# A change to a kernel

A Trainium2 kernel in raw Bass. Each change is traced through the code before it is run; then its result is given, and at the end why.

## The inputs

From the reference program:

~~~python
D_MODEL = 2048
BATCH = 1
SEQ = 256
DEPTH = 1
D_MIX = D_MODEL
SSD_WIDTH = D_MIX // 2
ATT_WIDTH = D_MIX - SSD_WIDTH
SSD_HEAD_DIM = 64
SSD_HEADS = SSD_WIDTH // SSD_HEAD_DIM
SSD_GROUPS = 2
SSD_STATE = 128
SSD_CHUNK = 128
CONV_WIDTH = 4
CONV_CH = SSD_WIDTH + 2 * SSD_GROUPS * SSD_STATE
ATT_HEAD_DIM = 64
ATT_HEADS = ATT_WIDTH // ATT_HEAD_DIM
ATT_KV_HEADS = 4
ATT_GROUP = ATT_HEADS // ATT_KV_HEADS
KV_WIDTH = ATT_KV_HEADS * ATT_HEAD_DIM
CMP_BLOCK = 32
CMP_STRIDE = 16
CMP_HIDDEN = 256
SEL_BLOCK = 64
N_SELECT = 16
WINDOW = 512
Q_BLOCK = 128
N_BRANCH = 3
ROPE_THETA = 500000.0
ROPE_DIM = ATT_HEAD_DIM // 4
D_FF = -((-8 * D_MODEL) // (3 * 256)) * 256
NORM_EPS = 1e-6
NEG_INF = -1e30
FORCE_SCORE = 1e4
IN_WIDTHS = (SSD_WIDTH, CONV_CH, SSD_HEADS, ATT_WIDTH, KV_WIDTH, KV_WIDTH, KV_WIDTH, KV_WIDTH, KV_WIDTH, KV_WIDTH, ATT_HEADS * N_BRANCH)
D_IN = sum(IN_WIDTHS)
D_MIX_2 = D_MODEL
D_FOX = D_MIX_2 // 2
D_HGRN = D_MIX_2 - D_FOX
FOX_HEADS = 8
def setup_inputs(seed=0):
    out = dict(first_inputs(seed))
    for name, value in second_inputs(seed + 1).items():
        if name != "x":
            out[name + "_2"] = value
    return out
def setup_inputs(seed=0):
    import zlib
    import numpy as np
    out = dict(_drawn_inputs(seed))
    spreads = {}
    factors = {'conv_b': 2.723,
     'cmp_pe_k': 8.0,
     'g_mix_pre_2': 2.698,
     'g_hgrn_out_2': 34.892,
     'g_mix_post_2': 32.732,
     'g_ffn_pre_2': 41.439,
     'conv_b_2': 40.329,
     'g_ffn_post_2': 187.303,
     'g_ple_in_2': 189.705,
     'g_ple_post_2': 200.0}
    for name, (base, spread) in spreads.items():
        noise = np.random.default_rng([zlib.crc32(name.encode()), seed]).standard_normal(out[name].shape)
        drawn = base * np.exp(spread * noise) if base else spread * noise
        out[name] = jnp.asarray(drawn.astype(out[name].dtype))
    for name, factor in factors.items():
        out[name] = (out[name] * factor).astype(out[name].dtype)
    return out
~~~

## The kernel

This version passes the check below. Parts that the changes do not touch are left out, as marked.

~~~python
from contextlib import ExitStack
import numpy as np
import concourse.bass as bass
from concourse import mybir
F32 = mybir.dt.float32
F32R = mybir.dt.float32r
U8 = mybir.dt.uint8
ALU = mybir.AluOpType
ACT = mybir.ActivationFunctionType
AX = mybir.AxisListType
ds = bass.ds
P = 128
TOK = 256
NT = TOK // P
D = 2048
KT = D // P
# ... lines 17 to 36 left out
FF = 5632
FKT = FF // P
# ... lines 39 to 46 left out
CW = 512
SK = 2
RING = 4
NFF = FF // CW
# ... lines 51 to 56 left out
V_ATTN, V_FFN, V_GMIX, V_GFFN, V_GPLE, V_SSD, V_CB = 0, 16, 32, 48, 64, 80, 88
# ... lines 58 to 94 left out
CONV_TILES = [11, 10, 9, 8, 7, 6, 5, 4, 3, 2, 1, 0]
# ... lines 96 to 101 left out
def plan():
# ... lines 103 to 116 left out
    out, chunk, step = {}, 0, 0
    for name, chunks, kt in table:
# ... lines 119 to 124 left out
def two_blocks(nc, a, upto=99):
    G, WIDTH = plan()
    NSTEP = len(WIDTH)
    ctx = ExitStack()
    with ctx:
        def at(name, shape, dt, offset):
            size = int(np.prod(shape[1:])) * (1 if dt == U8 else 4)
            assert offset % 32 == 0 and offset + size <= nc.sbuf_usable_end, (name, offset + size)
            return nc.alloc_sbuf_tensor_at(name, shape, dt, offset=offset)
        STEP_B = SK * CW * 4
        o_ring = (nc.sbuf_base + 511) // 512 * 512
        raw = at("raw", [P, RING, SK * CW], F32, o_ring)
        whi = at("whi", [P, RING, SK * CW], F32R, o_ring + RING * STEP_B)
        wlo = at("wlo", [P, RING, SK * CW], F32R, o_ring + 2 * RING * STEP_B)
        o_h = o_ring + 3 * RING * STEP_B
        H = at("H", [P, NT, D], F32, o_h)
# ... lines 141 to 146 stand in the diff
        JQ = at("JQ", [P, NT, CW], F32, o_a + NT * D * 4 + 4096)
        o_c = o_a + 2 * KT * TOK * 4
        C = at("C", [P, C_N], F32, o_c)
        o_c += (C_N * 4 + 31) // 32 * 32
        MK = at("MK", [P, len(LEVELS) * P], U8, o_c)
        o_c += len(LEVELS) * P
        VT = at("VT", [P, V_N], F32, o_c)
# ... lines 154 to 160 left out
        SM = at("SM", [P, 16], F32, o_c)
# ... lines 162 to 167 left out
        o_gp = (o_c + 511) // 512 * 512
        o_b = o_gp + D * 4
# ... lines 170 to 230 left out
        def in1_home(c):
            return in1_homes[c]
        GATES = ZW[:, :, O_GATE - O_KW:O_GATE - O_KW + 3 * NH]
        DTS = ZX[:, :, CONV1:CONV1 + SSD_H]
        NM, SUM = AT[:, 96:160], AT[:, 160:224]
        FH = at("FH", [P, FKT, TOK], F32R, o_b)
# ... lines 237 to 245 stand in the diff
        SQ = Z2[:, :, O2_HF:O2_HF + W2]
        KB = Z2[:, :, O2_HG:O2_HG + W2]
        LG = [Z2[:, :, O2_V:O2_V + W2], Z2[:, :, O2_HG:O2_HG + W2]]
        o_y = (o_b + NT * D_IN2 * 4 + 511) // 512 * 512
        HQ = at("HQ", [P, NT, W2], F32, o_y)
        HKT = at("HKT", [P, NT, W2], F32, o_y + 8192)
# ... lines 252 to 255 left out
        OHG = at("OHG", [P, 8, TOK], F32R, o_a)
        OLG = at("OLG", [P, 8, TOK], F32R, o_a + 8192)
# ... lines 258 to 268 left out
        pg = ctx.enter_context(nc.psum_tensor("pg", [P, 4, CW], F32))
        pt = ctx.enter_context(nc.psum_tensor("pt", [P, 4, CW], F32))
        def sem(name):
            return ctx.enter_context(nc.semaphore(name))
        raw_landed = [sem(f"raw_landed{i}") for i in range(RING)]
        hi_ready, lo_ready, step_used = sem("hi_ready"), sem("lo_ready"), sem("step_used")
        chunk_out = [sem("chunk_out0"), sem("chunk_out1")]
# ... lines 276 to 282 left out
        ss1, root, rstd_ready = sem("ss1"), sem("root"), sem("rstd_ready")
# ... lines 284 to 302 left out
        yd_sum, st_sum, st_ready, yo_sum, z_silu, ys_ready = (
            sem("yd_sum"), sem("st_sum"), sem("st_ready"), sem("yo_sum"), sem("z_silu"), sem("ys_ready"))
        xt_out = sem("xt_out")
        q_turned, q_out, cs_sum, cs_ready, cs_exp = sem("q_turned"), sem("q_out"), sem("cs_sum"), sem("cs_ready"), sem("cs_exp")
        pc_ready, pc_turned, pct_ready, s_scaled = sem("pc_ready"), sem("pc_turned"), sem("pct_ready"), sem("s_scaled")
        gates, roped, k_turned, k_out = sem("gates"), sem("roped"), sem("k_turned"), sem("k_out")
# ... lines 309 to 316 stand in the diff
        fp_turned, fp_out, fo_sum, fo_out = sem("fp_turned"), sem("fp_out"), sem("fo_sum"), sem("fo_out")
        hg_ln, hg_sig, hg_lf = sem("hg_ln"), sem("hg_sig"), sem("hg_lf")
        hc_sum, hc_out, hq_turned, hq_out, hk_turned, hk_out = (
            sem("hc_sum"), sem("hc_out"), sem("hq_turned"), sem("hq_out"), sem("hk_turned"), sem("hk_out"))
        lv_diff, lv_exp, lv_mul, lv_sum = sem("lv_diff"), sem("lv_exp"), sem("lv_mul"), sem("lv_sum")
# ... lines 322 to 325 left out
        ident = C[:, C_ID:C_ID + P]
# ... lines 327 to 330 left out
        def in1_bank(c, t):
            return pg[:, (2 * c + t) % 3, :]
        misc = pg[:, 3, :]
# ... lines 334 to 339 left out
        def bc(ap, *shape):
            return ap.to_broadcast([P, *shape])
        def chunks_read(eng, n):
            for t in range(NT):
                eng.wait_ge(chunk_out[t], n)
# ... lines 345 to 357 left out
        def _(sp):
# ... lines 359 to 365 left out
            def chunk(w, c0, width, j0, j1, s, d):
                for j in range(j0, j1):
                    n = s + j
                    if n >= RING:
                        sp.wait_ge(lo_ready, n - RING + 1 + d)
                    src = a[w][0, j * SK * P:(j + 1) * SK * P, ds(c0, width)].rearrange("(k p) n -> p k n", p=P)
                    dst = raw[:, n % RING, 0:SK * width].rearrange("p (k n) -> p k n", k=SK)
                    load(dst, src, raw_landed[n % RING])
# ... lines 374 to 413 left out
        def _(pool):
# ... lines 415 to 434 left out
            def load_w1(w, dst, i, step):
                pool.wait_ge(step_used, step)
# ... lines 437 to 445 left out
            def rope(z):
                for t in range(NT):
# ... lines 448 to 458 left out
                    pool.tensor_tensor(x2, RK[:, 2], RK[:, 3], ALU.add).then_inc(k_rot, 1)
                    rot[0] += 1
                    pool.wait_ge(k_rot, rot[0])
            if upto >= 2:
# ... lines 463 to 471 left out
                pool.wait_ge(step_used, 22)
# ... lines 473 to 490 left out
                pool.wait_ge(step_used, 60)
                load(PIN[:], a["p_2"][0, 0].rearrange("(t p) d -> p t d", p=P), p_landed)
            if upto >= 10:
                pool.wait_ge(f_lo, NFF)
                load(GP[:], a["final_norm_w"].partition_broadcast(P), gain_landed)
                pool.wait_ge(step_used, G["down1"]["end"])
# ... lines 497 to 499 left out
            if upto >= 18:
                pool.wait_ge(f_lo, 2 * NFF)
# ... lines 502 to 505 left out
        def _(act):
            A = nc.scalar.activation
            chain = [0]
            no = lambda *_: None
# ... lines 510 to 514 left out
            def split(n, d=0, w=None):
# ... lines 516 to 518 left out
                act.wait_ge(raw_landed[n % RING], 16 * (n // RING + 1) + d * (16 // RING))
                if n >= RING:
                    act.wait_ge(step_used, n - RING + 1 + d)
                A(whi[:, n % RING, 0:w], raw[:, n % RING, 0:w], ACT.Copy).then_inc(hi_ready, 1)
# ... lines 523 to 542 left out
            def evac_copy(dst, g, scale=1.0):
                def f(c, dc, used):
                    b = 2 * ((g["C"] + c) % 2)
                    w = g["chunks"][c][2]
                    if c == 0 and isinstance(dc, int) and g["C"] in norms:
                        act.wait_ge(rstd_ready, norms[g["C"]])
# ... lines 549 to 585 left out
            def prep(p, cols, hi, c, kt0=0):
                for g in (2 * c, 2 * c + 1):
                    act.wait_ge(turned, quarters(p) + g + 1)
                    src = pt[:, g % 4, :].rearrange("p (k n) -> p k n", k=2)
                    for k in range(2):
                        kt = 2 * g + k
# ... lines 592 to 597 left out
            def silu(k0, k1):
                act.wait_ge(cv_sum, 12 - k0)
                A(XC[:, k0:k1, :], XC[:, k0:k1, :], ACT.Silu).then_inc(cv_act, 1)
            def conv_tap(i):
                kt = CONV_TILES[i]
                act.wait_ge(cv_turned, i + 1)
                act.wait_ge(vec_ready, 4)
                A(XC[:, kt, :], conv_place(i), ACT.Identity, bias=VT[:, V_CB + kt:V_CB + kt + 1],
                  scale=VT[:, V_CW + 3 * CK1 + kt:V_CW + 3 * CK1 + kt + 1]).then_inc(cv_first, 1)
            def z_gate(i):
                chunks_read(act, Z_IN + i)
                z = ZZ[:, :, i * CW:(i + 1) * CW]
                A(z, z, ACT.Silu).then_inc(z_silu, 1)
            def x_back(i):
# ... lines 612 to 615 left out
                A(XT[:, :, (1 - i) * CW:(2 - i) * CW], pt[:, 0:2, :], ACT.Copy).then_inc(xt_out, 1)
            def dt_exps():
                act.wait_ge(dt_u, 1)
                A(SD[:, 2:4, :], SD[:, 2:4, :], ACT.Exp, scale=-1.0).then_inc(dt_exp, 1)
# ... lines 620 to 642 left out
            def states():
                act.wait_ge(st_sum, 1)
                A(STA[:], pt[:, 2:4, :], ACT.Copy).then_inc(st_ready, 1)
            def hid_silu():
                act.wait_ge(hid_sum, 1)
                A(HT_[0:60, :], pt[0:60, 0, :], ACT.Silu).then_inc(hid_act, 1)
            def hid_out():
                act.wait_ge(hid_turned, 1)
                hid = pt[:, 1, 0:256].rearrange("p (b c) -> p b c", c=64)
                A(HK[:], hid[:, 0:2, 0:60], ACT.Copy).then_inc(hid_act, 1)
# ... lines 653 to 664 left out
            def q_copy(n):
# ... lines 666 to 671 left out
                A(dst, src, ACT.Copy).then_inc(q_out, 1)
            def k_copy(b):
                act.wait_ge(k_turned, b + 1)
                A(KTT[:, b], pt[:, 2:4, :].rearrange("p b (c n) -> p (b c) n", n=TOK), ACT.Copy).then_inc(k_out, 1)
# ... lines 676 to 682 left out
            def pc_copy(n):
                act.wait_ge(pc_turned, n + 1)
                if n == 0:
                    act.wait_ge(consts_set, 3)
                    A(PCT[:, 0].rearrange("p t k n -> p (t k n)"), pt[:, 2, :], ACT.Copy).then_inc(pct_ready, 1)
                else:
                    A(PCT[:, 1, n - 1].rearrange("p k n -> p (k n)"), misc[:, 0:TOK], ACT.Copy).then_inc(pct_ready, 1)
# ... lines 690 to 697 left out
            def p_copy(v, kb):
# ... lines 699 to 701 left out
                A(PT[:, v % 2, kb], bank4(2), ACT.Copy).then_inc(p_out, 1)
            def o_high(v):
                b, t, kv = UNITS[v]
                act.wait_ge(o_sum, v + 1)
                A(OHA[:, 2 * kv:2 * kv + 2, t * P:(t + 1) * P], pt[:, 3, 0:TOK].rearrange("p (x n) -> p x n", x=2), ACT.Copy).then_inc(o_hi, 1)
# ... lines 707 to 792 left out
            def ffn(g, hooks, between):
                N, S_ = g["N"], g["S"]
                def pair(c, d, between={}):
                    for h in range(4):
                        hooks[h](c, d)
                        for j in range(4):
                            between.get(4 * h + j, no)()
                            split(N + c * 16 + 4 * (h + 1) + j, d * 16, CW)
                pair(0, 0, between)
                with act.Fori(0, NFF - 1) as i:
                    pair(1, i)
            def down(g, hooks, evac, between={}):
                N, S_, n = g["N"], g["S"], len(g["chunks"])
                for c in range(n):
                    for j in range(S_):
                        if c == 0 and j % 4 == 0 and j // 4 < len(hooks):
                            hooks[j // 4]()
                        between.get((c, j), no)()
                        split(N + c * S_ + RING + j)
                    evac(c, 0, N + (c + 1) * S_)
            F1, F2 = G["ffn1"], G["ffn2"]
            def f1_hi(c, d):
                act.wait_ge(f_turned, c + d)
                A(FH[:, ds((d + c - 1) * 4, 4), :], pt[:, 0:2, :].rearrange("p b (c n) -> p (b c) n", n=TOK), ACT.Copy)\
                    .then_inc(f_hi, 1)
            def f1_silu(c, d):
                b = 2 * (F1["C"] % 2)
                act.wait_ge(step_used, F1["N"] + 16 * c + 8 + d * 16)
                if c:
                    chunks_read(act, F1["C"] + 2 * c + d * 2)
                else:
                    act.wait_ge(rstd_ready, 3)
# ... lines 825 to 860 stand in the diff
                act.wait_ge(fq_turned, 1)
                A(QF[:], pt[:].rearrange("p b (c n) -> p (b c) n", n=TOK), ACT.Copy).then_inc(fq_out, 1)
            def fox_log():
                act.wait_ge(lf_ready, 1)
                A(SF_[:, 16:32], SF_[:, 16:32], ACT.Exp, scale=-1.0).then_inc(lf_exp, 1)
                act.wait_ge(lf_exp, 1)
                A(SF_[:, 16:32], SF_[:, 16:32], ACT.Ln, bias=1.0).then_inc(lf_ln, 1)
            def fox_sums():
                act.wait_ge(fc_sum, 1)
                A(CB[:], pt[:].rearrange("p b (c n) -> p (b c) n", n=TOK), ACT.Copy, scale=-1.0).then_inc(fc_out, 1)
            def fox(u):
                if u < 8:
                    nk = P * (1 + FOX_UNITS[u][0])
                    act.wait_ge(fs_max, u + 1)
                    for j in range(2):
                        x = SF[:, u % 2, j, 0:nk]
                        ins = A(x, x, ACT.Exp, bias=SF_[:, 64 + 2 * u + j:65 + 2 * u + j], scale=1.0,
                                accum_out=SF_[:, 80 + 2 * u + j:81 + 2 * u + j])
                    ins.then_inc(fs_exp, 1)
                if 1 <= u < 9:
# ... lines 881 to 884 left out
                    A(PF[:, (u - 1) % 2, :, 0:t + 1, :],
                      bank4(2).rearrange("p (j k) n -> p j k n", j=2)[:, :, 0:t + 1, :], ACT.Copy).then_inc(fp_out, 1)
# ... lines 887 to 889 left out
            def hgrn_sig():
                chunks_read(act, G["in2"]["C"] + HF_IN)
                A(KB, f, ACT.Sigmoid, scale=-1.0).then_inc(hg_sig, 1)
# ... lines 893 to 895 left out
            def hgrn_sums():
                act.wait_ge(hc_sum, 1)
                A(CUM[:].rearrange("p t n -> p (t n)"), pt[:].rearrange("p b n -> p (b n)"), ACT.Copy).then_inc(hc_out, 1)
            def hgrn_q():
                act.wait_ge(hq_turned, 1)
                A(HQ[:].rearrange("p t n -> p (t n)"), pt[:].rearrange("p b n -> p (b n)"), ACT.Copy).then_inc(hq_out, 1)
# ... lines 902 to 914 left out
            def lv_copy(l):
                act.wait_ge(lv_sum, l + 2)
                b = lv_bank(l)
                if l == 0:
                    A(HX[:], pt[:, 0:2, :].rearrange("p b (h n) -> p (b h) n", n=P), ACT.Copy).then_inc(lv_copied, 1)
# ... lines 920 to 932 left out
            def ho_root():
                act.wait_ge(hn_sq, 1)
                A(HN[:, 16:32], HN[:, 0:16], ACT.Sqrt, scale=1.0 / P, bias=EPSC[:, 0:1]).then_inc(hn_root, 1)
            def hg_gate(i):
                chunks_read(act, G["in2"]["C"] + HG0_IN + i)
                x = Z2[:, :, O2_HG + i * CW:O2_HG + (i + 1) * CW]
                A(x, x, ACT.Silu).then_inc(hg_silu, 1)
# ... lines 940 to 986 left out
            for i in range(30):
                between.get(i, no)()
                split(G["out2"]["N"] + RING + i)
# ... lines 990 to 993 left out
            take_root(5, D)
            f2_in = lambda c: lambda: prep(5, lambda k: V_GFFN + k, AH, c)
            def norm_ffn2():
                act.wait_ge(h_block, 4)
                for t in range(NT):
                    ins = A(XN[:, t, :], H[:, t, :], ACT.Square, accum_out=SM[:, t:t + 1])
                ins.then_inc(ss1, 1)
                take_root(6, D)
            f2_in(0)()
            split(F2["N"] + 2)
# ... lines 1004 to 1011 stand in the diff
            g = G["down2"]
            S_ = g["S"]
            evac = evac_squares(g, 8)
            hooks = {0: lambda: f2_up(NFF, 0), 4: lambda: f2_conv_up(NFF, 0), 12: lambda: f2_hi(NFF, 0), S_ + 2: p_parts}
            for i in range(4 * S_ - 2):
                hooks.get(i, no)()
                split(g["N"] + RING + i)
# ... lines 1019 to 1022 left out
            take_root(7, D)
            if upto < 18: return
            p0, g = G["proj"], G["ple"]
            def e_copy(c):
                act.wait_ge(step_used, p0["N"] + c + 1)
                for t in range(NT):
                    A(E[:, t, c * CW:(c + 1) * CW], e_bank(c, t), ACT.Copy).then_inc(e_out, 1)
# ... lines 1030 to 1049 left out
            def gate_out(c, t):
# ... lines 1051 to 1053 left out
                else:
                    act.wait_ge(step_used, g["N"] + (c + 1) * 8)
                if c:
                    act.wait_ge(e_ready, 2 * c)
                A(GS[:, t, :], pg[:, b + t, :], ACT.Sigmoid, scale=SM[:, 4 + t:5 + t]).then_inc(chunk_out[t], 1)
# ... lines 1059 to 1062 left out
            for c in range(4):
# ... lines 1064 to 1066 left out
                if c == 0:
                    act.wait_ge(rstd_ready, 9)
# ... lines 1069 to 1080 left out
        def _(dve):
            V = nc.vector
            chain = [0]
            no = lambda *_: None
# ... lines 1085 to 1089 left out
            def split(n, d=0, w=None):
# ... lines 1091 to 1094 left out
                V.tensor_tensor(wlo[:, n % RING, 0:w], raw[:, n % RING, 0:w], whi[:, n % RING, 0:w].bitcast(F32),
                                ALU.subtract).then_inc(lo_ready, 1)
# ... lines 1097 to 1116 left out
            def evac_copy(dst, g, scaled=False):
                def f(c, dc, used):
                    b = 2 * ((g["C"] + c) % 2)
                    w = g["chunks"][c][2]
                    dve.wait_ge(step_used, used)
# ... lines 1122 to 1126 left out
                    ins.then_inc(chunk_out[1], 1)
                return f
            def evac_in1(c):
                g = G["in1"]
                w = g["chunks"][c][2]
                dve.wait_ge(step_used, 8 * (c + 1))
                V.tensor_scalar(in1_home(c)[:, 1], in1_bank(c, 1)[:, 0:w], SM[:, 5:6], None, ALU.mult).then_inc(chunk_out[1], 1)
            def evac_gained(dst, g, n0):
                def f(c, dc, used):
# ... lines 1136 to 1138 left out
                    for t in range(NT):
                        dve.wait_ge(sq_ready, n0 + 2 * c + t + 1)
                        ins = V.tensor_tensor(dst[:, t, c * CW:(c + 1) * CW], pg[:, b + t, :], GP[:, c * CW:(c + 1) * CW], ALU.mult)
                        ins.then_inc(chunk_out[t], 1)
                    if c:
                        dve.wait_ge(gained, n0 // 2 + c)
                    V.memset(SM[:, 12:13], 0.0).then_inc(gained, 1)
                return f
            def evac_add(g):
                def f(c, dc, used):
                    b = 2 * ((g["C"] + c) % 2)
                    dve.wait_ge(step_used, used)
                    for t in range(NT):
                        x = H[:, t, ds(dc * CW + c * CW, CW)]
                        V.tensor_tensor(x, pg[:, b + t, :], x, ALU.add).then_inc(chunk_out[t], 1)
# ... lines 1154 to 1161 left out
            def rstd(i, n, before=False):
                if i not in (5, 7, 9):
                    dve.wait_ge(root, i + 1)
                link(V.tensor_scalar(SM[:, 6:8], SM[:, 0:2], -0.5 / n, -0.5 * EPS, ALU.mult, ALU.add))
                dve.wait_ge(root, i + 1)
                inverse(SM[:, 4:6], SM[:, 6:8], SM[:, 2:4], SM[:, 8:10], SM[:, 10:12], SM[:, 4:6] if before else None)\
                    .then_inc(rstd_ready, 1)
                dve.wait_ge(rstd_ready, i + 1)
            def squares(i, src, junk):
                V.tensor_tensor_reduce(junk, src, src, 1.0, 0.0, ALU.mult, ALU.add, SM[:, 1:2]).then_inc(ss1, 1)
            def norm(i, src, n, junk, dst, before=False):
                squares(i, src, junk)
                rstd(i, n, before)
                if dst is not None:
                    V.tensor_scalar(dst, src, SM[:, 5:6], None, ALU.mult).then_inc(xn1, 1)
            def post_sums(n):
                dve.wait_ge(sq_ready, n)
                V.tensor_reduce(SM[:, 0:2], PS[:], AX.X, ALU.add).then_inc(ss1, 1)
# ... lines 1180 to 1191 left out
            def prep_part(p, cols, hi, lo, g):
                dve.wait_ge(a_hi, quarters(p) + g + 1)
                src = pt[:, g % 4, :].rearrange("p (k n) -> p k n", k=2)
                for k in range(2):
                    kt = 2 * g + k
# ... lines 1197 to 1199 left out
            def prep(p, cols, hi, lo, c, kt0=0):
                for g in (2 * c, 2 * c + 1):
                    dve.wait_ge(a_hi, quarters(p) + g + 1)
                    src = pt[:, g % 4, :].rearrange("p (k n) -> p k n", k=2)
                    for k in range(2):
                        kt = 2 * g + k
# ... lines 1206 to 1223 left out
            def conv(i):
                kt, src = CONV_TILES[i], conv_place(i)
# ... lines 1226 to 1246 left out
            def dt_rest():
# ... lines 1248 to 1257 left out
                V.tensor_tensor(dt2(2), dt2(4), bc(SD[:, 14, :].unsqueeze(1), 2, 16), ALU.mult).then_inc(adt_ready, 1)
# ... lines 1259 to 1264 left out
            def c_by_b():
                dve.wait_ge(cb_sum, 1)
                V.tensor_tensor(CBM[:], bank4(3), bc(C[:, C_TRI:C_TRI + P].unsqueeze(1), 4, P), ALU.mult).then_inc(cb_masked, 1)
            def decayed(n):
# ... lines 1269 to 1272 left out
                V.tensor_tensor(m, m, bc(CBM[:, 2 * t + g, :].unsqueeze(1), 8, P), ALU.mult).then_inc(m_ready, 1)
            def x_by_dt(i):
# ... lines 1275 to 1277 left out
                V.tensor_tensor(x(XD), x(XT), bc(SD[:, 0:2, 8 * g:8 * g + 8].unsqueeze(3), 2, 8, HD), ALU.mult).then_inc(xd_ready, 1)
            hd = lambda z: z.rearrange("p (h d) -> p h d", d=HD)
            def x_decayed():
                dve.wait_ge(xd_ready, 2)
                dve.wait_ge(decay_col, 1)
                V.tensor_tensor(hd(XS[:]), hd(XD[:, 0, :]), bc(SD[:, 11, :].unsqueeze(2), 16, HD), ALU.mult).then_inc(xs_ready, 1)
# ... lines 1284 to 1298 left out
            def cmp_values():
                dve.wait_ge(cmp_sum, 1)
                for h in range(NKV):
                    V.tensor_tensor(BD[:, h, :, :], bc(pt[:, 2, h * HD:(h + 1) * HD].unsqueeze(1), 4, HD),
                                    bc(C[:, C_BLK:C_BLK + 4].unsqueeze(2), 4, HD), ALU.mult).then_inc(cmp_kv, 1)
# ... lines 1304 to 1321 left out
            def cs_scores(i):
# ... lines 1323 to 1329 left out
                V.tensor_tensor(flat, flat, bc(CX[:, 0:16].unsqueeze(2), 16, NCMP), ALU.subtract).then_inc(cs_ready, 1)
# ... lines 1331 to 1342 left out
            def s_masks(u):
# ... lines 1344 to 1351 left out
                V.tensor_tensor(x[:, :, :, 0:nk], src, bc(mask, 2, 2, nk), ALU.add).then_inc(s_masked, 1)
# ... lines 1353 to 1356 left out
            def s_scale(v):
# ... lines 1358 to 1367 left out
                V.tensor_tensor(x, x, bc(co.unsqueeze(2), 4, nk), ALU.mult).then_inc(s_scaled, 1)
# ... lines 1369 to 1452 left out
            def ffn(g, hooks, between):
                N = g["N"]
                def pair(c, d, between={}):
                    for h in range(4):
                        hooks[h](c, d)
                        for j in range(4):
                            between.get(4 * h + j, no)()
                            split(N + c * 16 + 4 * (h + 1) + j, d * 16, CW)
                pair(0, 0, between)
                with dve.Fori(0, NFF - 1) as i:
                    pair(1, i)
            def down(g, hooks, evac, between={}):
                N, S_, n = g["N"], g["S"], len(g["chunks"])
                for c in range(n):
                    for j in range(S_):
                        if c == 0 and j % 4 == 0 and j // 4 < len(hooks):
                            hooks[j // 4]()
                        between.get((c, j), no)()
                        split(N + c * S_ + RING + j)
                    evac(c, 0, N + (c + 1) * S_)
            F1, F2 = G["ffn1"], G["ffn2"]
            def after(f):
                return lambda c, d: f(c, d) if c else None
            def f1_h(c, d):
                b = 2 * ((F1["C"] + 1) % 2)
                dve.wait_ge(step_used, F1["N"] + 16 * c + d * 16)
                chunks_read(dve, F1["C"] + 2 * c - 1 + d * 2)
                if c > 1 or not isinstance(d, int):
                    dve.wait_ge(f_turned, c - 1 + d)
                for t in range(NT):
                    V.scalar_tensor_tensor(HT[:, t, :], pg[:, b + t, :], SM[:, 4 + t:5 + t], SG[:, t, :], ALU.mult, ALU.mult)\
                        .then_inc(chunk_out[t], 1)
            def f1_lo(c, d):
                dve.wait_ge(f_hi, c + d)
# ... lines 1487 to 1497 stand in the diff
                    for k in range(4):
                        x = dst[:, k, 2 - j:TOK]
                        ins = V.scalar_tensor_tensor(x, src[:, k, 0:TOK - 2 + j], VT[:, ds(k0 + V_CW2 + j * 88 + k, 1)], x,
                                                     ALU.mult, ALU.add)
                    if j:
                        ins.then_inc(c_part, 1)
# ... lines 1504 to 1525 stand in the diff
                b8 = bc(BV[:, B_BF:B_BF + 8].unsqueeze(1), 2, 8)
                link(V.tensor_tensor(v.rearrange("p (t h) -> p t h", t=2), Z2[:, :, O2_F:O2_F + 8], b8, ALU.add))
                V.scalar_tensor_tensor(e, v, -1.0, v, ALU.mult, ALU.max).then_inc(lf_ready, 1)
            def fox_log():
                v, e = SF_[:, 0:16], SF_[:, 16:32]
# ... lines 1531 to 1535 left out
            def fox(u):
# ... lines 1537 to 1552 left out
                if u >= 2:
# ... lines 1554 to 1558 left out
                    V.tensor_tensor(YF[:, t, hp * 256:(hp + 1) * 256].rearrange("p (j n) -> p j n", j=2),
                                    pt[:, 3, 0:256].rearrange("p (j n) -> p j n", j=2),
                                    bc(SF_[:, 100:102].unsqueeze(2), 2, P), ALU.mult).then_inc(fo_out, 1)
# ... lines 1562 to 1574 left out
            def lv_differ(l):
                if l == 0:
# ... lines 1577 to 1583 left out
                    V.tensor_tensor(x1[:, :, 1, :], c1[:, :, 1, :], c1[:, :, 0, 63:64].to_broadcast([P, 8, 64]), ALU.add).then_inc(lv_diff, 1)
# ... lines 1585 to 1615 left out
            def lv_take(l):
# ... lines 1617 to 1624 left out
                V.copy_predicated(dst, bc(mask.unsqueeze(1), 16, n, b), src).then_inc(lv_taken, 1)
# ... lines 1626 to 1630 left out
            def ho_sums():
                dve.wait_ge(ho_out, 2)
                V.tensor_reduce(HN[:, 0:16].rearrange("p (t h) -> p t h", h=HG_N), heads(SQ), AX.X, ALU.add).then_inc(hn_sq, 1)
# ... lines 1634 to 1644 left out
            V.tensor_copy(VT[:, 0:16], pg[:, 0, 0:16]).then_inc(vec_ready, 1)
            dve.wait_ge(vec_ready, 1)
            def vectors():
# ... lines 1648 to 1652 left out
                V.tensor_tensor(g, g, VT[:, V_FIN:V_FIN + KT], ALU.mult).then_inc(vec_ready, 1)
# ... lines 1654 to 1712 left out
            f2_in = lambda c: lambda: prep(5, f2_cols, AH, AL, c)
            post_sums(8)
            rstd(5, D)
            dve.wait_ge(gained, 3)
            post_first(MIX)
            prep_part(5, f2_cols, AH, AL, 0)
            post_add(MIX, 1)
            prep_part(5, f2_cols, AH, AL, 1)
            split(F2["N"] + 2)
            f2_in(1)()
            split(F2["N"] + 3)
            post_add(MIX, 2)
            if upto < 17: return
            def last_add():
# ... lines 1727 to 1734 stand in the diff
            g = G["down2"]
            S_ = g["S"]
            evac = evac_gained(FO, g, 8)
            hooks = {0: lambda: f2_up(NFF, 0), 4: lambda: f2_conv_up(NFF, 0), 12: lambda: f2_lo(NFF, 0), S_ + 2: p_parts}
            for i in range(4 * S_ - 2):
                hooks.get(i, no)()
                split(g["N"] + RING + i)
# ... lines 1742 to 1748 left out
            rstd(7, D)
# ... lines 1750 to 1766 left out
            def e_gated(c, t):
                dve.wait_ge(chunk_out[t], p0["C"] + c + 1)
# ... lines 1769 to 1790 left out
        def _(pe):
            mm, tr = nc.tensor.matmul, nc.tensor.transpose
            no = lambda *_: None
            def step(n, d, b, kt0, w, first, last, hi=AH, lo=AL):
                pe.wait_ge(lo_ready, n + 1 + d)
                for k in range(SK):
                    wh = whi[:, n % RING, k * w:(k + 1) * w]
                    wl = wlo[:, n % RING, k * w:(k + 1) * w]
# ... lines 1799 to 1805 left out
                ins.then_inc(step_used, 1)
            def chunk(g, c, j0=0, j1=None, dc=0, dn=0, hi=AH, lo=AL, before=None):
                C_ = g["C"] + c
                w = g["chunks"][c][2]
                for j in range(j0, g["S"] if j1 is None else j1):
                    if j == 0 and (C_ >= 2 or not isinstance(dc, int)):
                        chunks_read(pe, C_ - 1 + dc)
                    if before:
                        before(j)
                    step(g["N"] + c * g["S"] + j, dn, 2 * (C_ % 2), SK * j, w, j == 0, j == g["S"] - 1, hi, lo)
# ... lines 1816 to 1822 left out
            def last_two(n, b, kt0, hi, lo):
                for t in range(NT):
                    o = pg[:, b + t, :]
                    for i in range(2):
                        if t == 0:
                            pe.wait_ge(lo_ready, n + i + 1)
                        for k in range(SK):
                            wh = whi[:, (n + i) % RING, k * CW:(k + 1) * CW]
                            wl = wlo[:, (n + i) % RING, k * CW:(k + 1) * CW]
# ... lines 1832 to 1838 left out
                    else:
                        ins.then_inc(step_used, 2)
            def step_in1(n):
                c, j = divmod(n, 8)
                w = IN1[c][1]
                pe.wait_ge(lo_ready, n + 1)
                for t in range(NT):
                    if j == 0 and c:
                        pe.wait_ge(chunk_out[1 - t], c - 1 + t)
                    o = in1_bank(c, t)[:, 0:w]
                    for k in range(SK):
                        wh = whi[:, n % RING, k * w:(k + 1) * w]
                        wl = wlo[:, n % RING, k * w:(k + 1) * w]
# ... lines 1852 to 1856 left out
                ins.then_inc(step_used, 1)
# ... lines 1858 to 1869 left out
            def first(p, src, quarter, hi, lo, g, when={0: (0, 1), 1: (2,), 3: (3,)}):
                def before(j):
                    for c in when.get(j, ()):
                        quarter(c)
                        turn(p, src, c)
                    pe.wait_ge(a_lo, quarters(p) + (min(j + 1, 4) if p == 1 else j + 1))
                chunk(g, 0, hi=hi, lo=lo, before=before)
            def last_quarter(g, p):
                def before(j):
                    if j == 2:
                        chunks_read(pe, g["C"] + 4)
                        turn(p, h_tiles, 3)
                    pe.wait_ge(a_lo, quarters(p) + j + 1)
                return before
            def turning(g, p, c):
                def before(j):
                    if j == 2:
                        chunks_read(pe, g["C"] + c)
                        turn(p, h_tiles, c - 1)
# ... lines 1889 to 2040 left out
            def conv_turn(i):
                kt, dst = CONV_TILES[i], conv_place(i)
# ... lines 2043 to 2058 left out
            def a_sums():
# ... lines 2060 to 2063 left out
                mm(misc[:, 32:48], ONES[:], SD[:, 2, :], start=True, stop=True).then_inc(acum_sum, 1)
# ... lines 2065 to 2119 left out
            def side(n):
# ... lines 2121 to 2185 left out
                if n in (110, 114, 122):
                    c = (110, 114, 122).index(n)
                    chunks_read(pe, G["out1"]["C"] + c + 1)
                    turn(2, h_tiles, c)
            F1, F2 = G["ffn1"], G["ffn2"]
            def f1_turn(c, d):
                chunks_read(pe, F1["C"] + 2 * c + d * 2)
                if c > 1 or not isinstance(d, int):
                    pe.wait_ge(f_lo, c - 1 + d)
                for k in range(4):
                    for t in range(NT):
                        ins = tr(pt[:, k // 2, (k % 2) * TOK + t * P:(k % 2) * TOK + (t + 1) * P], HT[:, t, k * P:(k + 1) * P], ident)
                ins.then_inc(f_turned, 1)
            def f1_pair(c, d):
                dc, dn = d * 2, d * 16
                if c:
                    chunk(F1, 2 * c, 0, 4, dc, dn)
                    f1_turn(c, d)
                    chunk(F1, 2 * c, 4, 8, dc, dn)
# ... lines 2205 to 2234 stand in the diff
                    f(1, i)
            def post_turns(p, hi, lo, b0, j, half):
                if j == 0:
                    pe.wait_ge(h_first, half)
                    turn_part(p, 0)
                    pe.wait_ge(h_block, b0 + 1)
                    turn_part(p, 1)
                elif j in (1, 3, 5):
                    c = (j + 1) // 2
                    pe.wait_ge(h_block, b0 + c + 1)
                    turn(p, h_tiles, c)
                pe.wait_ge(a_lo, quarters(p) + j + 1)
# ... lines 2247 to 2253 left out
            def down(g, turn_last, f0, before):
                pe.wait_ge(f_lo, f0 + NFF - 1)
                chunk(g, 0, 0, 4, hi=FH, lo=FL)
                turn_last()
                chunk(g, 0, 4, 20, hi=FH, lo=FL)
                pe.wait_ge(f_lo, f0 + NFF)
                chunk(g, 0, 20, hi=FH, lo=FL)
                for c in range(1, 4):
                    two = g is G["down2"] and c == 3
                    chunk(g, c, 0, g["S"] - 2 if two else g["S"], hi=FH, lo=FL, before=before(c))
                if two:
                    last_two(g["end"] - 2, 2 * ((g["C"] + 3) % 2), FKT - 2 * SK, FH, FL)
# ... lines 2266 to 2389 left out
            tr(pg[:, 0, 0:16], VR[0:16, 0, :], C[0:16, 0:16]).then_inc(vec_turned, 1)
# ... lines 2391 to 2406 left out
            pe.wait_ge(chunk_out[0], len(IN1))
            def out1(c, j0, j1, n0):
                def before(j):
                    side(96 + n0 + j)
                    if c == 0 and j < 4:
                        pe.wait_ge(a_lo, quarters(1) + j + 1)
# ... lines 2413 to 2451 left out
            last_two(G["out2"]["end"] - 2, 2 * ((G["out2"]["C"] + 3) % 2), 2 * SK, OHG, OLG)
            if upto < 17: return
            pairs(f2_pair)
            def turn_p(c):
                def before(j):
                    if c == 1 and j == 1:
                        pe.wait_ge(p_landed, 16)
                        for k in range(2):
                            for t in range(NT):
# ... lines 2461 to 2467 stand in the diff
            def proj(c):
                if c in (0, 3):
                    chunks_read(pe, p0["C"] - (1 if c == 0 else 0))
                n = p0["N"] + c
                pe.wait_ge(lo_ready, n + 1)
                for k in range(SK):
                    wh = whi[:, n % RING, k * CW:(k + 1) * CW]
                    wl = wlo[:, n % RING, k * CW:(k + 1) * CW]
                    for t in range(NT):
# ... lines 2477 to 2479 left out
                        mm(o, xh, wh, start=k == 0, stop=False)
                        mm(o, xh, wl, start=False, stop=False)
                        ins = mm(o, xl, wh, start=False, stop=k == SK - 1)
                ins.then_inc(step_used, 1)
# ... lines 2484 to 2545 left out
~~~

## The check

Each version is built for the chip and then run in the instruction-level simulator with its race detector on. The run must end, and the outputs must be finite and agree with the reference within bounds. A version can fail by a data race, a semaphore race, a deadlock, NaN or inf, wrong values, a read of memory that it has not written, or a refusal by the build. The simulator fills memory that was never written with NaN and refuses most reads of bytes that still belong to an earlier tile.

## Change 1, to the kernel above

~~~diff
--- before.py
+++ after.py
@@ -141,6 +141,7 @@
         o_a = o_h + NT * D * 4
         AH = at("AH", [P, KT, TOK], F32R, o_a)
         AL = at("AL", [P, KT, TOK], F32R, o_a + KT * TOK * 4)
+        A2 = at("A2", [P, 2, KT, TOK], F32R, o_a)
         FO = at("FO", [P, NT, D], F32, o_a)
         PH = at("PH", [P, 2, TOK], F32R, o_a + NT * D * 4)
         PL = at("PL", [P, 2, TOK], F32R, o_a + NT * D * 4 + 2048)
@@ -237,9 +238,10 @@
         FL = at("FL", [P, FKT, TOK], F32R, o_b + FKT * TOK * 4)
         SG = at("SG", [P, NT, CW], F32, o_gp)
         HT = at("HT", [P, NT, CW], F32, o_gp + 4096)
-        UT = at("UT", [P, NT, CW], F32, o_gp)
+        UT = at("UT", [P, 4, TOK], F32, o_gp)
         GC = at("GC", [P, 4, TOK], F32, o_gp + 4096)
         UC = at("UC", [P, 4, TOK], F32, o_b + 2 * FKT * TOK * 4)
+        RB = at("RB", [P, TOK], F32, o_b + 2 * FKT * TOK * 4 + 4096)
         Z2 = at("Z2", [P, NT, D_IN2], F32, o_b)
         YF = Z2[:, :, 0:W2]
         YO = Z2[:, :, O2_HQ:O2_HQ + W2]
@@ -309,8 +311,9 @@
         s_sum, s_masked, s_max, s_exp = sem("s_sum"), sem("s_masked"), sem("s_max"), sem("s_exp")
         p_turned, p_out, o_sum, o_hi, o_out = sem("p_turned"), sem("p_out"), sem("o_sum"), sem("o_hi"), sem("o_out")
         f_turned, f_hi, f_lo = sem("f_turned"), sem("f_hi"), sem("f_lo")
-        c_turned, c_first, c_part, c_sum, c_silu, c_prod = (
-            sem("c_turned"), sem("c_first"), sem("c_part"), sem("c_sum"), sem("c_silu"), sem("c_prod"))
+        rb_sum, rb_out, c_in = sem("rb_sum"), sem("rb_out"), sem("c_in")
+        c_first, c_part, c_sum, c_silu, c_prod = (
+            sem("c_first"), sem("c_part"), sem("c_sum"), sem("c_silu"), sem("c_prod"))
         lf_exp, lf_ln, lf_ready = sem("lf_exp"), sem("lf_ln"), sem("lf_ready")
         fq_turned, fq_out, fk_out, fc_sum, fc_out = sem("fq_turned"), sem("fq_out"), sem("fk_out"), sem("fc_sum"), sem("fc_out")
         fs_sum, fs_max, fs_exp = sem("fs_sum"), sem("fs_max"), sem("fs_exp")
@@ -825,36 +828,38 @@
                 for t in range(NT):
                     A(SG[:, t, :], pg[:, b + t, :], ACT.Silu, scale=SM[:, 4 + t:5 + t]).then_inc(chunk_out[t], 1)
             def f2_up(c, d):
-                b = 2 * ((F2["C"] + 1) % 2)
                 act.wait_ge(step_used, F2["N"] + 16 * c + d * 16)
-                act.wait_ge(c_turned, 2 * c - 1 + d * 2)
-                A(UT[:, 0, :], pg[:, b, :], ACT.Copy, scale=SM[:, 4:5]).then_inc(chunk_out[0], 1)
                 act.wait_ge(c_sum, 2 * c - 1 + d * 2)
-                A(GC[:], GC[:], ACT.Silu).then_inc(c_silu, 1)
+                A(UT[:], pt[:, :, TOK:2 * TOK], ACT.Copy).then_inc(chunk_out[0], 1)
             def conv_first(src, dst, k0):
                 for k in range(4):
                     ins = A(dst[:, k, :], src[:, k, :], ACT.Identity, bias=VT[:, ds(k0 + V_CB2 + k, 1)],
                             scale=VT[:, ds(k0 + V_CW2 + 2 * 88 + k, 1)])
                 ins.then_inc(c_first, 1)
             def f2_conv_up(c, d):
-                act.wait_ge(c_turned, 2 * c + d * 2)
-                conv_first(pt[:, 2:4, :].rearrange("p b (c n) -> p (b c) n", n=TOK), UC, d * 4 + (c - 1) * 4 + FKT)
+                act.wait_ge(c_in, 2 * c + d * 2)
+                conv_first(UT, UC, d * 4 + (c - 1) * 4 + FKT)
+                act.wait_ge(c_sum, 2 * c - 1 + d * 2)
+                A(GC[:], GC[:], ACT.Silu).then_inc(c_silu, 1)
             def f2_gate(c, d):
-                b = 2 * (F2["C"] % 2)
                 act.wait_ge(step_used, F2["N"] + 16 * c + 8 + d * 16)
                 if c:
-                    act.wait_ge(c_turned, 2 * c + d * 2)
+                    act.wait_ge(c_sum, 2 * c + d * 2)
+                    A(UT[:], pg[:, :, TOK:2 * TOK], ACT.Copy).then_inc(chunk_out[0], 1)
                 else:
-                    act.wait_ge(rstd_ready, 7)
-                A(UT[:, 0, :], pg[:, b, :], ACT.Copy, scale=SM[:, 4:5]).then_inc(chunk_out[0], 1)
+                    b = 2 * (F2["C"] % 2)
+                    A(UT[:, 0:2, :], pg[:, b, :].rearrange("p (i n) -> p i n", i=2), ACT.Copy).then_inc(chunk_out[0], 1)
+            def f2_roots():
+                act.wait_ge(rb_sum, 1)
+                A(RB[:], pg[:, 2 * ((F2["C"] + 1) % 2), 0:TOK], ACT.Copy).then_inc(rb_out, 1)
             def f2_hi(c, d):
                 act.wait_ge(c_prod, c + d)
                 A(FH[:, ds((d + c - 1) * 4, 4), :], UC[:], ACT.Copy).then_inc(f_hi, 1)
             def f2_conv_gate(c, d):
-                act.wait_ge(c_turned, 2 * c + 1 + d * 2)
+                act.wait_ge(c_in, 2 * c + 1 + d * 2)
                 if c:
                     act.wait_ge(c_prod, c + d)
-                conv_first(pt[:, 0:2, :].rearrange("p b (c n) -> p (b c) n", n=TOK), GC, d * 4 + c * 4)
+                conv_first(UT, GC, d * 4 + c * 4)
             def after(f):
                 return lambda c, d: f(c, d) if c else None
             def fox_q():
@@ -1004,8 +1009,8 @@
             f2_in(1)()
             split(F2["N"] + 3)
             if upto < 17: return
-            ffn(F2, [after(f2_up), after(f2_conv_up), lambda c, d: (f2_gate(c, d), after(f2_hi)(c, d)), f2_conv_gate],
-                {2: f2_in(2), 4: f2_in(3), 6: norm_ffn2})
+            ffn(F2, [after(f2_up), after(f2_conv_up), lambda c, d: (f2_gate(c, d), after(f2_hi)(c, d)), after(f2_conv_gate)],
+                {2: f2_in(2), 4: f2_in(3), 6: norm_ffn2, 12: f2_roots, 14: lambda: f2_conv_gate(0, 0)})
             def p_parts():
                 act.wait_ge(p_tr, 1)
                 A(PH[:], pt[:, 3, :].rearrange("p (k n) -> p k n", k=2), ACT.Copy).then_inc(p_hi, 1)
@@ -1487,11 +1492,14 @@
                 x = FH[:, ds((d + c - 1) * 4, 4), :].bitcast(F32)
                 V.tensor_tensor(FL[:, ds((d + c - 1) * 4, 4), :], pt[:, 0:2, :].rearrange("p b (c n) -> p (b c) n", n=TOK), x, ALU.subtract)\
                     .then_inc(f_lo, 1)
+            roots = bc(RB[:].unsqueeze(1), 4, TOK)
+            def f2_whole(src, n, d):
+                dve.wait_ge(chunk_out[0], n + d * 2)
+                V.tensor_tensor(UT[:], src[:, :, 0:TOK], UT[:], ALU.add).then_inc(chunk_out[1], 1)
+                dve.wait_ge(chunk_out[1], n + d * 2)
+                V.tensor_tensor(UT[:], UT[:], roots, ALU.mult).then_inc(c_in, 1)
             def f2_up(c, d):
-                b = 2 * ((F2["C"] + 1) % 2)
-                dve.wait_ge(step_used, F2["N"] + 16 * c + d * 16)
-                dve.wait_ge(c_turned, 2 * c - 1 + d * 2)
-                V.tensor_scalar(UT[:, 1, :], pg[:, b + 1, :], SM[:, 5:6], None, ALU.mult).then_inc(chunk_out[1], 1)
+                f2_whole(pt, F2["C"] + 2 * c, d)
             def conv_rest(src, dst, k0, nth):
                 dve.wait_ge(c_first, nth)
                 for j in (1, 0):
@@ -1504,22 +1512,26 @@
                         dve.wait_ge(c_part, nth)
                 ins.then_inc(c_sum, 1)
             def f2_conv_up(c, d):
-                conv_rest(pt[:, 2:4, :].rearrange("p b (c n) -> p (b c) n", n=TOK), UC, d * 4 + (c - 1) * 4 + FKT, 2 * c + d * 2)
+                conv_rest(UT, UC, d * 4 + (c - 1) * 4 + FKT, 2 * c + d * 2)
                 dve.wait_ge(c_sum, 2 * c + d * 2)
                 dve.wait_ge(c_silu, c + d)
                 V.tensor_tensor(UC[:], UC[:], GC[:], ALU.mult).then_inc(c_prod, 1)
             def f2_gate(c, d):
-                b = 2 * (F2["C"] % 2)
-                dve.wait_ge(step_used, F2["N"] + 16 * c + 8 + d * 16)
-                if c:
-                    dve.wait_ge(c_turned, 2 * c + d * 2)
-                V.tensor_scalar(UT[:, 1, :], pg[:, b + 1, :], SM[:, 5:6], None, ALU.mult).then_inc(chunk_out[1], 1)
+                f2_whole(pg, F2["C"] + 2 * c + 1, d)
+            def f2_gate_first():
+                b = 2 * (F2["C"] % 2) + 1
+                dve.wait_ge(step_used, F2["N"] + 8)
+                dve.wait_ge(rb_out, 1)
+                two = bc(RB[:].unsqueeze(1), 2, TOK)
+                V.tensor_tensor(UT[:, 2:4, :], pg[:, b, :].rearrange("p (i n) -> p i n", i=2), two, ALU.mult).then_inc(chunk_out[1], 1)
+                dve.wait_ge(chunk_out[0], F2["C"] + 1)
+                V.tensor_tensor(UT[:, 0:2, :], UT[:, 0:2, :], two, ALU.mult).then_inc(c_in, 1)
             def f2_lo(c, d):
                 dve.wait_ge(f_hi, NFF + c + d)
                 V.tensor_tensor(FL[:, ds((d + c - 1) * 4, 4), :], UC[:], FH[:, ds((d + c - 1) * 4, 4), :].bitcast(F32), ALU.subtract)\
                     .then_inc(f_lo, 1)
             def f2_conv_gate(c, d):
-                conv_rest(pt[:, 0:2, :].rearrange("p b (c n) -> p (b c) n", n=TOK), GC, d * 4 + c * 4, 2 * c + 1 + d * 2)
+                conv_rest(UT, GC, d * 4 + c * 4, 2 * c + 1 + d * 2)
             def fox_abs():
                 chunks_read(dve, G["in2"]["C"] + F_IN)
                 v, e = SF_[:, 0:16], SF_[:, 16:32]
@@ -1727,8 +1739,8 @@
                 evac(3, 0, G["out2"]["N"] + 32)
                 dve.wait_ge(gained, 4)
                 post_add(MIX, 3)
-            ffn(F2, [after(f2_up), after(f2_conv_up), lambda c, d: (f2_gate(c, d), after(f2_lo)(c, d)), f2_conv_gate],
-                {2: f2_in(2), 3: last_add, 4: f2_in(3), 7: lambda: rstd(6, D)})
+            ffn(F2, [after(f2_up), after(f2_conv_up), after(lambda c, d: (f2_gate(c, d), f2_lo(c, d))), after(f2_conv_gate)],
+                {2: f2_in(2), 3: last_add, 4: f2_in(3), 7: lambda: rstd(6, D), 13: f2_gate_first, 15: lambda: f2_conv_gate(0, 0)})
             def p_parts():
                 dve.wait_ge(p_hi, 1)
                 V.tensor_tensor(PL[:], pt[:, 3, :].rearrange("p (k n) -> p k n", k=2), PH[:].bitcast(F32), ALU.subtract).then_inc(p_lo, 1)
@@ -2205,30 +2217,47 @@
                 else:
                     chunk(F1, 0, before=last_quarter(G["out1"], 2))
                 chunk(F1, 2 * c + 1, dc=dc, dn=dn)
-            def f2_turn(b0, nth):
-                for k in range(4):
-                    for t in range(NT):
-                        ins = tr(pt[:, b0 + k // 2, (k % 2) * TOK + t * P:(k % 2) * TOK + (t + 1) * P], UT[:, t, k * P:(k + 1) * P], ident)
-                ins.then_inc(c_turned, 1)
-            def f2_turn_up(c, d):
-                chunks_read(pe, F2["C"] + 2 * c + d * 2)
-                if c > 1 or not isinstance(d, int):
-                    pe.wait_ge(c_sum, 2 * (c - 1) + d * 2)
-                f2_turn(2, 0)
+            def f2_step(n, d, k, i, o, both, first, last):
+                kt, r, p = SK * ((n - F2["N"]) % 8) + k, n % RING, slice(k * CW + i * P, k * CW + (i + 1) * P)
+                wh, wl = whi[:, r, p], wlo[:, r, p]
+                if both:
+                    mm(o.rearrange("p (a n) -> p a n", a=2), wh, A2[:, :, kt, :], start=first, stop=False)
+                else:
+                    mm(o, wh, AH[:, kt, :], start=first, stop=False)
+                    mm(o, wh, AL[:, kt, :], start=False, stop=False)
+                return mm(o[:, 0:TOK], wl, AH[:, kt, :], start=False, stop=last)
+            def f2_chunk(c, m, d, j0=0, j1=8, before=no):
+                place = (pg, pt)[m]
+                b = 2 * (F2["C"] % 2)
+                for j in range(j0, j1):
+                    if j == 0:
+                        chunks_read(pe, F2["C"] + 2 * c + m - 1 + d * 2)
+                    before(j)
+                    n = F2["N"] + 16 * c + 8 * m + j
+                    pe.wait_ge(lo_ready, n + 1 + d * 16)
+                    for k in range(SK):
+                        for i in range(4):
+                            both = c > 0 or m > 0
+                            o = place[:, i, :] if both else pg[:, b + i // 2, (i % 2) * TOK:(i % 2 + 1) * TOK]
+                            ins = f2_step(n, d, k, i, o, both, j == 0 and k == 0 and (both or i % 2 == 0),
+                                          j == 7 and k == SK - 1 and (both or i % 2 == 1))
+                    ins.then_inc(step_used, 1)
+            def f2_roots():
+                pe.wait_ge(rstd_ready, 7)
+                chunks_read(pe, F2["C"])
+                for t in range(NT):
+                    o = pg[:, 2 * ((F2["C"] + 1) % 2), t * P:(t + 1) * P]
+                    ins = mm(o, bc(SM[:, 4 + t:5 + t], P), ident, start=True, stop=True)
+                ins.then_inc(rb_sum, 1)
             def f2_pair(c, d):
-                dc, dn = d * 2, d * 16
                 if c:
-                    chunk(F2, 2 * c, 0, 4, dc, dn)
-                    f2_turn_up(c, d)
-                    chunk(F2, 2 * c, 4, 8, dc, dn)
+                    f2_chunk(c, 0, d)
+                    f2_chunk(c, 1, d)
                 else:
-                    chunk(F2, 0, before=lambda j: post_turns(5, AH, AL, 0, j, 1))
-                chunk(F2, 2 * c + 1, 0, 4, dc, dn)
-                chunks_read(pe, F2["C"] + 2 * c + 1 + d * 2)
-                if c:
-                    pe.wait_ge(c_sum, 2 * c - 1 + d * 2)
-                f2_turn(0, 0)
-                chunk(F2, 2 * c + 1, 4, 8, dc, dn)
+                    f2_chunk(0, 0, 0, before=lambda j: post_turns(5, AH, AL, 0, j, 1))
+                    f2_chunk(0, 1, 0, 0, 3)
+                    f2_roots()
+                    f2_chunk(0, 1, 0, 3, 8)
             def pairs(f):
                 f(0, 0)
                 with pe.Fori(0, NFF - 1) as i:
@@ -2461,7 +2490,7 @@
                                 ins = tr(pt[:, 3, (2 * k + t) * P:(2 * k + t + 1) * P], PIN[:, t, k * P:(k + 1) * P], ident)
                         ins.then_inc(p_tr, 1)
                 return before
-            down(G["down2"], lambda: f2_turn_up(NFF, 0), NFF, turn_p)
+            down(G["down2"], no, NFF, turn_p)
             if upto < 18: return
             pe.wait_ge(p_lo, 1)
             p0, g = G["proj"], G["ple"]
~~~

### Trace

1. The hunks, in order.
 - `A2`: F32R `[P,2,KT,TOK]` at `o_a`, over `AH` and `AL`.
 - `UT` becomes `[P,4,TOK]` at `o_gp`. `RB` (1024 bytes) is new, behind `UC`.
 - `c_turned` goes; `rb_sum`, `rb_out`, `c_in` arrive.
 - ACT: `f2_up`, `f2_conv_up`, `f2_gate`, `f2_conv_gate` read whole-`pt`/`pg` halves into `UT`; `f2_roots` is new. The hooks change (12 and 14).
 - DVE: `f2_whole` and `f2_gate_first` are new; convolutions read `UT`; hooks 13 and 15.
 - PE: transposed products in `f2_step`/`f2_chunk`, plus `f2_roots`. `down` gets `no` in place of the last turn.

2. Addresses. `AH` takes KT*TOK*4 = 16384 bytes, and `AL` starts at `o_a + 16384`. `A2[:,0]` is therefore `AH` and `A2[:,1]` is `AL`, same dtype. `UT` is 4*256*4 = 4096 bytes, as before, and ends where `GC` starts. `UC` is 4096 bytes, so `RB` begins at its end. `RB` adds 1 KiB; the total cannot be formed because the constants' sizes are left out. Whether a left-out buffer lies there is also not printed.

3. Arithmetic. `mm(o..., wh, A2[:, :, kt, :])` takes 128 weight columns as stationary and 2*256 = 512 moving columns, one 2 KiB bank. The first half collects wh·hi, the second wh·lo; `mm(o[:, 0:TOK], wl, AH[:, kt, :])` adds wl·hi to the first. The sum of the halves has the old three terms, with channels on partitions and tokens on the free axis. That is the layout the old transposes made, so `conv_first`'s columns `k0 + k` still match. `p` picks `k*CW + i*P`, agreeing with the ring's `(k n)`. `kt = SK*((n-N)%8)+k` runs 0 to 15. Both 16 and 8 are multiples of RING, so `n % RING` is right with `d`.

4. Written bits. For `both`, the first matmul of each bank has start and covers the bank. For chunk 0, two 256-column groups share a bank: start is only on even i. Does i = 1 then add old data? The Trainium skill's PSUM page says `first_mm` clears the bits of the whole bank, and a later matmul without it overwrites where they are clear. i = 0 runs first, i = 1 never starts again, so both sums are right. Stop falls on a half bank; the same page says `last_mm` has no observable effect on hardware.

5. Roots. `mm(o, bc(SM[:, 4+t:5+t], P), ident)` gives out[m,n] = SM[n,4+t], the token's root on every partition. The second start clears only bits; nothing accumulates. Both operands are F32 in SBUF. Its bank is `2*((C+1)%2)`, that of out2's last chunk; `chunks_read(pe, F2["C"])` waits for its evacuation. `rstd_ready` 7 comes from DVE's hook 7, when splits through N+10 are made. PE asks after steps N+8..N+10. No cycle.

6. Pair 0. Chunk 1 starts on all four `pt` banks: are the quarter transposes read? `post_turns` waited `a_lo` through j = 7, which DVE raises after ACT's `a_hi`. Closed. ACT's `f2_gate(0)` waits N+8 and makes `chunk_out[0]` C+1. Could it precede DVE's own increments of `chunk_out[0]` in `last_add`? ACT's hook 6 waited `h_block` 4, which the DVE's `post_add(MIX, 3)` follows from `last_add`, so it could not. ACT hook 12 waits `rb_sum` and copies `RB`. DVE hook 13 waits `rb_out`, scales `UT[:, 2:4]`, waits `chunk_out[0]` C+1, scales `UT[:, 0:2]`, raises `c_in` to 1. ACT hook 14 waits `c_in` 1; DVE hook 15 waits `c_first` 1. At hook 14 ACT has made split N+17, and DVE needs only through N+16 for hook 13. No deadlock. The increment on the second DVE write also covers the first: the skill calls VectorE's queue strict FIFO, and the first write comes earlier in it.

7. GP against `UT`/`GC`. Gain columns 56:1080 lie under `UT`. Their evacuations are before chunk_out C-1, which PE waited for before F2's first step. `GC` is written after `c_in` 1, which follows `rb_out`, `rb_sum` and chunk_out C. Ordered.

8. Pair 1. PE's chunk 2 overwrites all of `pg` after chunk_out C+1 on both. `[1]` reaches C+1 only after `rb_out`, so the root bank is read too. ACT `f2_up`: step_used N+16, `c_sum` 1 (`UT` free), copies the lo halves, `chunk_out[0]` = C+2. DVE `f2_whole(pt, C+2)` adds the hi halves (one PSUM input, one SBUF), raises `chunk_out[1]`, waits for it, multiplies, `c_in` = 2. ACT and DVE touch the same banks in turn. PE refills `pt` at `chunks_read` C+2 on both semaphores.

9. Continuing: `conv_first` into `UC` waits `c_in` 2. Later, `c_in` 2c follows DVE's `f2_lo` of the previous pair in its queue, so `UC` is free. `c_first` 2, `c_sum` 2; silu of `GC` needs `c_sum` 1, product needs `c_silu` 1. `f2_gate` waits `c_sum` 2 before refilling `UT`; C+3, `c_in` 3, `c_first` 3. `GC` is refilled after `c_prod` 1. The silu moved behind `conv_first`, yet DVE's `conv_rest` needs only `c_first`, so nothing cycles.

10. A middle trip, c + d = 5: up uses C+10, `c_in` 10, `c_sum` 9; gate uses C+11, `c_in` 11, `c_sum` 10. The last trip, 10: chunk_out C+21, `c_in` 21, `c_sum` 21.

11. Tail. `f2_up(NFF)` waits step_used N+176 and `c_sum` 21, and makes C+22. Down2's chunk 0 needs C+21, when `pg` was last read. Chunk 1 needs C+22, before `turn_p` writes `pt[:, 3]` at j = 1. Dropping the last turn loses no ordering. The `f_hi` and `f_lo` counts are unchanged.

12. PE now writes `pt` while ACT and DVE read `pg`, and the reverse. Pair 0 has PE's root bank beside ACT's read of bank b; they are different banks. No collision.

13. Weighing. No fault follows. The riskiest new access is PE's reuse of all of `pg` for chunk 2, closed by `chunks_read(pe, F2["C"] + 2 * c + m - 1 + d * 2)` with `rb_out` before `chunk_out[1]`. What remains is the unseen room and neighbours of `RB`, and the F32R alias `A2`. The forecast is a pass.

Verdict before the run: it passes the check (chance of passing: 82 in 100).

### Result

The version read memory that it had not written, or went out of bounds.

~~~text
RuntimeError: Attempt to read data for sbuf tensor A2_55 (id: 12) accessed memory that's potentially conflicting with
  - AH_53 (line 133, 
~~~

## Trying a fix

The message, cut after `(line 133,`, says that a read of `A2_55` meets memory in conflict with `AH_53`. `AH`, `AL` and `A2` are three allocations over the same 32768 bytes at `o_a`. `prep` fills the operands through `AH` and `AL`; nothing ever writes through `A2`. Its first read is `A2[:, :, kt, :]` in `f2_step`, at step `N+8` of pair 0, where `both` is true. The addresses agree, as trace step 2 found, but the bytes belong to `AH`, and likely to `AL` in the second half. The added `at("A2", ...)` line set this off. A repair must give writers and readers one allocation. Making `AH` and `AL` views of `A2` does so and keeps the 512-column product; splitting that product would undo it. The other changed tensors, `UT` and `RB`, are written under their own names before being read.

~~~diff
--- before.py
+++ after.py
@@ -140,7 +140,6 @@
         H = at("H", [P, NT, D], F32, o_h)
         o_a = o_h + NT * D * 4
-        AH = at("AH", [P, KT, TOK], F32R, o_a)
-        AL = at("AL", [P, KT, TOK], F32R, o_a + KT * TOK * 4)
         A2 = at("A2", [P, 2, KT, TOK], F32R, o_a)
+        AH, AL = A2[:, 0], A2[:, 1]
         FO = at("FO", [P, NT, D], F32, o_a)
         PH = at("PH", [P, 2, TOK], F32R, o_a + NT * D * 4)
~~~

Every write through `AH` or `AL` now writes `A2`, so the wide read meets its own bytes. Shapes, addresses, counts and the space total stay the same; printed code already slices views such as `YF`. Two risks remain: a left-out line may need `AH` as an allocation, or a neighbour such as `PH` or `OHG` may conflict with the larger tensor. Code after step `N+8`, `RB` included, has not yet run either. A pass is likelier than not. Chance of passing: 77 in 100.

The patched version passed the check.

The run bears out the cause: with one allocation, the wide read is accepted and the outputs agree. The patch changes no address, value or wait, so it only quiets the check while the program does the same as before. It gives up no overlap and no part of the change, and no other printed place needs mending. The risks from left-out lines did not show. The patched version was not run on a chip.

## Why change 1 failed

The deciding rule comes from the check's text: the simulator refuses most reads of bytes that still belong to an earlier tile. The message, which sets `A2_55` against `AH_53`, and the pass with one allocation show that it goes by the tensor that wrote the bytes, not by address alone. Before the change, these operands were both written and read as `AH` and `AL`.

PE waits for `a_lo` before it uses each quarter, so by the code a chip would read the intended bytes in either version; only the checker objects (not run on a chip).

The trace in hindsight. Step 2 is the failure: "`A2[:,0]` is therefore `AH` and `A2[:,1]` is `AL`, same dtype." Equal addresses were taken as enough, and no step asked under which name the bytes had been written. Before the run, the printed check stated the ownership rule, the diff showed three separate `at(...)` calls, and the printed preps were called with `AH` and `AL`. Step 13 is false in "No fault follows": it named "the F32R alias `A2`" as a remainder and still forecast a pass. Step 1 is wrong about `f2_conv_up` and `f2_conv_gate`: they do not read `pt` or `pg` into `UT` but read `UT` and write `UC` and `GC`, as step 9 has it; the failure does not turn on this.

Step 9 holds: it names only DVE's `f2_lo` read of `UC`, but `f2_lo` itself waits for `f_hi`, so ACT's `f2_hi` read also precedes the `c_in` of the next pair's up half. The patched version passed with the counts and waits of the change untouched.

To carry over. When a change adds a second tensor name over bytes that other code writes, check that each read uses the name, or a view of the same tensor, under which the bytes were last written; matching offset, shape and dtype do not satisfy this simulator.
